# A change to a kernel

A Trainium2 kernel in Tile. Each change is traced through the code before it is run; then its result is given, and at the end why.

## The inputs

From the reference program:

~~~python
D_MODEL = 2048
BATCH = 1
SEQ = 512
DEPTH = 1
DEC_BATCH = 8
DEC_SEQ = 1
PAST_LEN = 256
PAGE_SIZE = 128
M_HEADS = 4
M_DK = 128
M_DV = 256
F_HEADS = 8
F_DH = 128
D_FF = 5632
CONV_W = 3
CHUNK = 128
Q_BLOCK = 128
NORM_EPS = 1e-6
M_QK = M_HEADS * M_DK
M_V = M_HEADS * M_DV
F_W = F_HEADS * F_DH
SPLIT_SIZES = (M_QK, M_QK, M_V, M_V, M_HEADS, M_HEADS, F_W, F_W, F_W, F_HEADS, D_MODEL, D_MODEL)
SPLIT_POINTS = tuple(sum(SPLIT_SIZES[:i + 1]) for i in range(len(SPLIT_SIZES) - 1))
P_IN = sum(SPLIT_SIZES)
IDX_M_FORGET = 5
IDX_F_FORGET = 9
kernel_name = 'hybrid_mlstm_fox_convffn_adaln_step'
~~~

The reference program's inputs, by name, type and shape:

~~~text
x_prompt: float32 [1, 512, 2048]
x_sample: float32 [8, 1, 2048]
c_prompt: float32 [1, 2048]
c_sample: float32 [8, 2048]
cache_k: float32 [1, 20, 128, 8, 128]
cache_v: float32 [1, 20, 128, 8, 128]
cache_logf: float32 [1, 20, 128, 8]
page_table: int32 [8, 2]
state_C: float32 [1, 8, 4, 256, 128]
state_n: float32 [1, 8, 4, 128]
state_m: float32 [1, 8, 4]
state_conv: float32 [1, 8, 2, 5632]
w_ada: float32 [1, 2048, 12288]
b_ada: float32 [1, 12288]
norm1_w: float32 [1, 2048]
w_in: float32 [1, 2048, 10256]
b_in: float32 [1, 10256]
m_hnorm_w: float32 [1, 1024]
f_qnorm_w: float32 [1, 128]
f_knorm_w: float32 [1, 128]
w_proj_a: float32 [1, 1024, 2048]
w_proj_b: float32 [1, 1024, 2048]
w_out: float32 [1, 2048, 2048]
norm2_w: float32 [1, 2048]
w_ffn_in: float32 [1, 2048, 11264]
conv_w: float32 [1, 3, 5632]
conv_b: float32 [1, 5632]
w_ffn_out: float32 [1, 5632, 2048]
~~~

## The kernel

This version passes the check below. Parts that the changes do not touch are left out, as marked.

~~~python
from contextlib import ExitStack
import numpy as np
import concourse.bass as bass
import concourse.tile as tile
from concourse import mybir
from concourse._compat import with_exitstack
from concourse.masks import make_identity
F32 = mybir.dt.float32
F32R = mybir.dt.float32r
BF16 = mybir.dt.bfloat16
I32 = mybir.dt.int32
AF = mybir.ActivationFunctionType
ALU = mybir.AluOpType
AX = mybir.AxisListType
P = 128
DM = 2048
KC = DM // P
SEQ = 512
NS = 8
N = SEQ + NS
HN = N // 2
# ... lines 22 to 27 left out
EPS = 1e-6
NEG = -1e30
NR = 6
NPRE = 11
NPH = 2
PRE_STEPS = 2
G_WAIT = 8
C_ADA = 0
# ... lines 36 to 45 left out
class Ordered:
    def __init__(self, tc, eng):
        self.tc, self.eng = tc, eng
    def __getattr__(self, op):
        return lambda *a, **k: self.tc.keep_in_program_order(getattr(self.eng, op)(*a, **k))
@with_exitstack
def tile_hybrid_step(ctx: ExitStack, tc: tile.TileContext, I, O):
    nc = tc.nc
    S, V, G, T = nc.scalar, nc.vector, nc.gpsimd, nc.tensor
    cp = ctx.enter_context(tc.tile_pool(name="cp", bufs=1))
    cm = tc.alloc_tile_pool(name="cm", bufs=1, side="right")
    wp = ctx.enter_context(tc.tile_pool(name="wp", bufs=2))
    hp = ctx.enter_context(tc.tile_pool(name="hp", bufs=2 * KC))
    sp = ctx.enter_context(tc.tile_pool(name="sp", bufs=33))
    tp = ctx.enter_context(tc.tile_pool(name="tp", bufs=4))
    pa = ctx.enter_context(tc.tile_pool(name="pa", bufs=2, space=bass.MemoryType.PSUM))
# ... lines 62 to 64 left out
    def nm(s):
        uid[0] += 1
        return f"{s}{uid[0]}"
    def const(shape, name, dt=F32):
        return cp.tile(shape, dt, tag=name, name=name)
    def mconst(shape, name, dt=F32):
        return cm.tile(shape, dt, tag=name, name=name)
    def st(name, dt=F32):
        return sp.tile([P, 528], dt, tag="s", name=nm(name))
    def pt(name, dt=F32):
        return sp.tile([P, 528], dt, tag="p", name=nm(name), bufs=8)
    def tiny(name):
        return tp.tile([P, 32], F32, tag="tiny", name=nm(name), bufs=12)
    def mm_ps(name):
        return pm.tile([P, 512], F32, tag="mm", name=nm(name))
    def acc_ps(name):
        return pa.tile([P, 2, 512], F32, tag="acc", name=nm(name))
    def dram(shape, name):
        return dp.tile(shape, F32, tag=nm(name), name=nm(name))
    def log_exp():
        tc.keep_in_program_order(S.preload_act_table_set("natural_log_exp_and_others"))
    def z2(t):
        return t[:, :N].rearrange("p (z n) -> p z n", z=2)
    ct = st("ct")[:, :KC * 9].rearrange("p (c n) -> p c n", c=KC)
    nc.sync.dma_start(ct, I["cT"])
    cs = const([P, KC, 32], "cs")
# ... lines 91 to 101 stand in the diff
    V.tensor_copy(identb, ident)
    ones = const([P, P], "ones")
    V.memset(ones, 1.0)
    mask_m = mconst([P, P], "mask_m")
    G.memset(mask_m, 0.0)
    G.affine_select(mask_m, mask_m, pattern=[[1, P]], compare_op=ALU.is_ge, fill=NEG,
                    base=0, channel_multiplier=-1)
    mask_f = mconst([P, P], "mask_f", BF16)
    G.memset(mask_f, 0.0)
    G.affine_select(mask_f, mask_f, pattern=[[-1, P]], compare_op=ALU.is_ge, fill=NEG,
                    base=0, channel_multiplier=1)
    tri = st("tri")
    G.memset(tri[:, :SEQ], 1.0)
    G.affine_select(tri[:, :SEQ], tri[:, :SEQ], pattern=[[1, SEQ]], compare_op=ALU.is_ge, fill=0.0,
                    base=0, channel_multiplier=-1)
    sv = const([P, C_ALL], "sv")
    S.dma_start(sv, I["small"])
# ... lines 119 to 121 left out
    V.tensor_copy(onesr, ones)
    sel = mconst([P, FH], "sel", F32R)
    V.tensor_tensor(sel, ident[:, :FH], ident[:, 32:32 + FH], op=ALU.add)
    def raw_tile():
        return wp.tile([P, 1024], F32, tag="raw", name=nm("raw"), bufs=8)
# ... lines 127 to 133 left out
    def wtwo(tiles, n):
        turn[0] += 1
        wh, wl = ((more[0] if more and turn[0] % 3 == 0 else wp).tile([P, 1024], F32R, tag=t, name=nm(t))
                  for t in ("wh", "wl"))
        m = n // len(tiles)
        for e, t in enumerate(tiles):
            o = slice(e * m, (e + 1) * m)
            S.copy(wh[:, o], t[:, :m])
            V.tensor_tensor(wl[:, o], t[:, :m], wh[:, o].bitcast(F32), op=ALU.subtract)
        return wh, wl
    def wsplit(src, raw=None):
        with tc.high_priority():
            return wtwo([raw or wraw(src)], src.shape[1])
    def on(f, *a):
        return lambda: f(*a)
# ... lines 149 to 151 left out
    def due():
        calls[0] += 1
        if pending and calls[0] % calls[2] < calls[1]:
            pending.pop(0)()
    def step():
        f = bg.pop(0) if bg else None
# ... lines 158 to 162 left out
    def dense(src, xs, name, raw=None):
        acc = acc_ps(name)
        K = len(xs)
        assert src.shape[1] == K * P
        if slow:
            slow.pop(0)()
        for k0 in range(0, K, 8):
            n = min(8, K - k0)
            due()
            wh, wl = wsplit(src[:, k0 * P:(k0 + n) * P], raw)
            for k in range(k0, k0 + n):
                xh, xl = xs[k]
                o = slice((k - k0) * P, (k - k0 + 1) * P)
                for i, (a, b) in enumerate(((wh, xh), (wh, xl), (wl, xh))):
                    for z in range(2):
                        T.matmul(acc[:, z, :HN], a[:, o], b[:, z * HN:(z + 1) * HN],
                                 start=(k == 0 and i == 0), stop=(k == K - 1 and i == 2))
                step()
        return acc[:, :, :HN]
    def split(pool, tag, src, name, n=N, eng=V):
        if pool is hp:
            hi = hp.tile([P, 528], F32R, tag="hl", name=nm(name + "h"))
            lo = hp.tile([P, 528], F32R, tag="hl", name=nm(name + "l"))
        else:
            hi, lo = st(name + "h", F32R), st(name + "l", F32R)
        S.copy(hi[:, :n], src[:, :n])
        eng.tensor_tensor(lo[:, :n], src[:, :n], hi[:, :n].bitcast(F32), op=ALU.subtract)
        return hi, lo
# ... lines 191 to 196 left out
    class Pair:
# ... lines 198 to 201 left out
        def load(self, *which):
            for i, j in which:
                self.s[i, j] = wraw(self.rows[i][:, j * 1024:(j + 1) * 1024])
# ... lines 205 to 210 left out
        def total(self, n):
            if n in self.made:
                return
            self.made.append(n)
            a, b = {1: ((1, 0), (1, 1)), 2: (1, (0, 0)), 4: ((0, 1), 2), 3: ((0, 0), (1, 0))}[n]
            out = []
            for u, v in zip(self.pieces(a), self.pieces(b)):
                t = pt("sw")
                V.tensor_tensor(t[:, :512], u, v, op=ALU.add)
                out.append(t)
            self.s[n] = out
        def split(self, n):
            src = {1: (0, 0), 2: (0, 1), 4: (1, 1), 5: 1, 6: 2, 3: 4, 7: 3}[n]
            whole = None if isinstance(src, int) or self.early == 1 else self.s[src]
            halves = self.pieces(src)
            self.w[n] = wtwo(halves if whole is None else [whole], 1024)
        def product(self, n):
            if n == 1:
                self.x, self.y, self.z = acc_ps("x")[:, 0, :HN], mm_ps("y")[:, :HN], mm_ps("z")[:, :HN]
            out = {1: self.x, 6: self.x, 7: self.x, 4: self.x, 5: self.y, 3: self.y, 2: self.z}[n]
            first = n in (1, 2, 5 if self.order == ORDER else 3)
            for k in range(8):
                three_of(out, self.w[n], k * P, self.X[n][k], first and k == 0, k == 7, skip_group_check=not first)
            del self.w[n]
        def ahead(self, r):
            if self.early == 2:
                for n in {-2: (1,), -1: (2,), 0: (4,), 1: (3,)}.get(r, ()):
                    self.total(n)
            if r + self.early < 7:
                self.split(self.order[r + self.early])
            if self.early == 1:
                for n in {-1: (1,), 0: (2,), 1: (4,), 2: (3,)}.get(r, ()):
                    self.total(n)
        def take(self, n):
            steady = self.order == ORDER
            if n == 1:
                self.tt = self.temp("tt")
                S.copy(self.tt[:, :HN], self.x)
            if n == (5 if steady else 3):
                S.copy(self.tt[:, HN:N], self.y)
            if n == 5 and not steady:
                V.tensor_tensor(self.tt[:, HN:N], self.y, self.tt[:, HN:N], op=ALU.subtract)
            if n == 6:
                self.tg = self.temp("tg")
                S.copy(self.tg[:, :HN], self.x)
# ... lines 256 to 263 left out
    def run_pairs(units, early, late, start=None):
        loads = {2: {1: ((0, 0),), 2: ((1, 0), (1, 1)), 5: ((0, 1),)},
                 1: {1: ((0, 0),), 3: ((1, 0), (1, 1)), 5: ((0, 1),)}}[early]
        for t in range(-early if start is None else start, 7 * len(units) + 5):
# ... lines 268 to 275 left out
            if nxt:
                if r in loads and now:
                    nxt.load(*loads[r])
# ... lines 279 to 284 left out
    eps = const([P, 1], "eps")
    V.memset(eps, EPS)
    def rsqrt(parts, scale, out=None, add=None):
        v, r, t = pt("rv"), out or st("rr"), pt("rt")
        o = slice(parts[0][1], parts[-1][2])
        for ps, a, b in parts:
            if add is None:
                S.activation(r[:, a:b], ps, AF.Ln, scale=scale, bias=eps)
                V.tensor_scalar(v[:, a:b], ps, scale, EPS, op0=ALU.mult, op1=ALU.add)
            else:
                V.scalar_tensor_tensor(v[:, a:b], ps, scale, add[:, a:b], op0=ALU.mult, op1=ALU.add)
        if add is not None:
            S.activation(r[:, o], v[:, o], AF.Ln)
        S.activation(r[:, o], r[:, o], AF.Exp, scale=-0.5)
        V.tensor_tensor(t[:, o], r[:, o], r[:, o], op=ALU.mult)
# ... lines 300 to 314 stand in the diff
        eng.tensor_tensor(lo[:, :N], src[:, :N], hi[:, :N].bitcast(F32), op=ALU.subtract)
        return hi, lo
    def sums_r(parts):
        ps = [mm_ps("ms") for _ in range(2)]
        for z in range(2):
            for i, t in enumerate(parts):
                T.matmul(ps[z][:, :HN], onesr, t[:, z * HN:(z + 1) * HN], start=(i == 0), stop=(i == 1))
        return [(ps[z][:, :HN], z * HN, (z + 1) * HN) for z in range(2)]
    def rows_r(src, n):
        t = st("rows", F32R)
        S.mul(t[:, :SEQ], tri[:, :SEQ], 0.0)
        S.copy(t[:n, :SEQ], src)
        V.tensor_tensor(t[32:32 + n, :SEQ], src, t[:n, :SEQ].bitcast(F32), op=ALU.subtract)
        return t
    def spread(rows, i, name):
        ps = mm_ps(name)
        T.matmul(ps, sel[:, i:i + 1].to_broadcast([P, P]), rows[:, :SEQ], start=True, stop=True)
        return ps
    ada = const([P, 96, 9], "ada")
    def ada_mm(ps, steps, pinned):
        for g, (k, w, first, last) in enumerate(steps):
            ins = T.matmul(ps[32 * g:32 * g + 32, :], cs[:, k, :], w, start=first, stop=last, tile_position=(0, 32 * g))
            if pinned and g == 0:
                tc.keep_in_program_order(ins)
    def ada_out(ps, n):
        sb = cm.tile([P, 512], F32, tag="ads", name=nm("ads"))
        tc.keep_in_program_order(S.copy(sb[:, :n * P], ps[:, :n * P]))
        return sb
    def ada_turn(sb, n):
        p2 = mm_ps("adq")
# ... lines 345 to 347 left out
    def wide(c, n):
        return sv[:, c:c + n].unsqueeze(2).to_broadcast([P, n, 9])
    def ada_add_one(c0, n, ncol):
        dst = ada[:, c0:c0 + n, :]
        V.tensor_scalar(dst, dst, 1.0, None, op0=ALU.add)
        V.tensor_tensor(dst, dst, wide(ncol, n), op=ALU.mult)
    class First:
        def __init__(self):
            self.todo = [(c0, n, k) for c0, n in phases for k in range(0, KC, 4 // n)]
            self.room = {"hl": 2 * KC, "s": 33 - KC - NPRE - 5}
            self.done = 0
            self.raws = {}
        def load(self, end=KC, n_max=99):
            while self.todo and n_max:
                n_max -= 1
                c0, n, k0 = self.todo[0]
                if c0 >= end:
                    return
                tag = "hl" if self.room["hl"] - 2 * (c0 - self.done) >= 2 else "s"
                if self.room[tag] < 2:
                    return
                self.todo.pop(0)
                self.room[tag] -= 2
                w, m = n * P, 4 // n
                for which in (SC1, SH1):
                    raw = (hp, sp)[tag == "s"].tile([P, 528], F32, tag=tag, name=nm("ar"))
                    r3 = raw[:, :m * w].rearrange("p (k c) -> p k c", k=m)
                    nc.sync.dma_start(r3, I["w_ada"][k0 * P:(k0 + m) * P, which * DM + c0 * P:which * DM + c0 * P + w]
                                      .rearrange("(k p) c -> p k c", p=P))
                    for i in range(m):
                        self.raws[c0, which, k0 + i] = (r3[:, i], tag if i == m - 1 else None)
        def part(self, c0, n, s):
            w = n * P
            if s == 0:
                self.ps = mm_ps("adp")
            steps = []
            for which in (SC1, SH1):
                for k in (2 * s, 2 * s + 1):
                    t, tag = self.raws.pop((c0, which, k))
                    if tag:
                        self.room[tag] += 1
                    steps.append((k, t, s == 0, s == KC // 2 - 1))
            ada_mm(self.ps[:, :w], steps, c0 > 0)
        def finish(self, c0, n):
            t = ada_turn(ada_out(self.ps, n), n)
            for i, which in enumerate((SC1, SH1)):
                d0 = which * 16 + c0
                dst = ada[:, d0:d0 + n, :]
                tc.keep_in_program_order(V.tensor_tensor(dst, t[:, :, 2 * i, :9], wide(C_ADA + d0, n), op=ALU.add))
                V.tensor_tensor(dst, t[:, :, 2 * i + 1, :9], dst, op=ALU.add)
            ada_add_one(SC1 * 16 + c0, n, C_N1 + c0)
            self.done = c0 + n
            self.room["hl"] -= 2 * n
            self.room["s"] += n
        def steps(self, c0, n):
            return [lambda s=s: self.part(c0, n, s) for s in range(KC // 2)] + [lambda: self.finish(c0, n)]
    def ada_steps(which):
        box = []
        col0 = which * DM
        def part(k):
            if k == 0:
                box.append(mm_ps("adp"))
            raw = [[wraw(I["w_ada"][i * P:(i + 1) * P, col0 + e * 1024:col0 + (e + 1) * 1024]) for e in range(2)]
                   for i in (k, k + 1)]
            for i in (k, k + 1):
                ada_mm(box[0], [(i, raw[i - k][g // 2][:, g % 2 * 512:(g % 2 + 1) * 512], i == 0, i == KC - 1)
                                for g in range(4)], False)
            if k == KC - 2:
                box.append(ada_out(box[0], 4))
        def last():
            t = ada_turn(box[1], 4)
            c0 = which * 16
            dst = ada[:, c0:c0 + 16, :].rearrange("p (g j) i -> p j g i", g=4)
            bias = wide(C_ADA + c0, 16).rearrange("p (g j) i -> p j g i", g=4)
            for j in range(4):
                V.tensor_tensor(dst[:, j], t[:, j, :, :9], bias[:, j], op=ALU.add)
            if which == SC2:
# ... lines 425 to 436 stand in the diff
        V.tensor_scalar(dst[:, c0:c1], src[:, c0:c1], ada[:, a, 0:1], None, op0=ALU.mult)
        if 1 in halves:
# ... lines 439 to 445 stand in the diff
    def load_group():
        if groups:
            c0, j0, m = groups.pop(0)
            raw = raw_tile()
# ... lines 450 to 514 stand in the diff
            for _ in range(PRE_STEPS):
                first.load()
            if j % m == 0:
# ... lines 518 to 541 stand in the diff
        wi[0] += 1
        if i < NPRE:
            return z2(pre[i]), pre[i], i
        return dense(I["w_in"][i], h, name), st(name), i
    NPG = 2
    ptb = mconst([P, NS * NPG], "ptb", I32)
    S.dma_start(ptb, I["page_table"].partition_broadcast(P))
    io = mconst([P, 1], "io", I32)
    tc.keep_in_program_order(G.iota(io, pattern=[[0, 1]], base=0, channel_multiplier=1))
    iof = mconst([P, 1], "iof")
    V.tensor_copy(iof, io)
    ptf = mconst([P, NS * NPG], "ptf")
    V.tensor_copy(ptf, ptb)
    V.tensor_scalar(ptf, ptf, float(P), iof, op0=ALU.mult, op1=ALU.add)
    idx_l = mconst([P, NS * NPG], "idx_l", I32)
    V.tensor_copy(idx_l, ptf)
    idx_h = []
    for e in range(2):
        t = mconst([P, NS * NPG], f"idxf{e}")
        V.tensor_scalar(t, ptf, 2.0, float(e), op0=ALU.mult, op1=ALU.add)
        ti = mconst([P, NS * NPG], f"idx{e}", I32)
        V.tensor_copy(ti, t)
        idx_h.append(ti)
    def gather(dst, src, idx):
        return G.indirect_dma_start(dst, None, src, bass.IndirectOffsetOnAxis(ap=idx, axis=0))
    lfg = mconst([P, NS * NPG, FH], "lfg")
    def lf_gather(i):
        tc.keep_in_program_order(gather(lfg[:, i, :], I["cache_logf"], idx_l[:, i:i + 1]))
    slow += [lambda i=i: lf_gather(i) for i in range(NS * NPG)]
    acc, gt, _ = w_in("gates")
    S.activation(z2(gt), acc, AF.Identity, bias=col(C_BG))
    ab, ge, gw, gq, lg = st("ab"), st("ge"), st("gw"), st("gq"), st("lg")
    S.activation(ab[:, :N], gt[:, :N], AF.Abs)
    S.activation(ge[:, :N], ab[:, :N], AF.Exp, scale=-1.0)
    V.tensor_scalar(ab[:, :N], ge[:, :N], 2.0, None, op0=ALU.add)
    S.activation(gq[:, :N], ab[:, :N], AF.Ln)
    S.activation(gq[:, :N], gq[:, :N], AF.Exp, scale=-1.0)
# ... lines 579 to 589 left out
    lt = mconst([P, NB, 40], "lt")
    aT = mconst([P, NB, MH], "aT")
    m0 = mconst([MH, NS], "m0")
    S.dma_start(m0, I["state_m"])
    n0 = mconst([P, MH, NS], "n0")
    S.dma_start(n0, I["state_n"])
    lfm = mconst([MH, NS], "lfm")
    V.tensor_copy(lfm, lg[32:32 + MH, SEQ:N])
    igs = mconst([MH, NS], "igs")
    V.tensor_copy(igs, gt[:MH, SEQ:N])
    lfx = mconst([FH, NS], "lfx")
    V.tensor_copy(lfx, lg[64:72, SEQ:N])
    msr = mconst([MH, NS], "msr")
    scr = mconst([MH, 3, NS], "scr")
    scb = mconst([P, MH, 3, NS], "scb")
    R = {}
    def g_turn():
        ps = mm_ps("ltp")
# ... lines 608 to 610 left out
    def g_cumsum():
        psf = mm_ps("F")
# ... lines 613 to 629 left out
        S.activation(m, m, AF.Exp, scale=-1.0)
# ... lines 631 to 636 left out
        ps = mm_ps("aTp")
# ... lines 638 to 642 left out
        V.tensor_tensor(msr, igs, lfm, op=ALU.subtract)
        V.tensor_tensor(msr, msr, m0, op=ALU.max)
        V.tensor_tensor(msr, msr, lfm, op=ALU.add)
# ... lines 646 to 652 left out
        ps = mm_ps("scb")
# ... lines 654 to 662 left out
    def m_proj(kind):
        acc, t, n = w_in("m" + kind)
# ... lines 665 to 693 left out
        ps = mm_ps("ST")
# ... lines 695 to 700 left out
        hi = st("dh", F32R)
        lo = hi[:, 256:] if w <= 256 else st("dl", F32R)
# ... lines 703 to 706 left out
        ps = mm_ps("qkt")
# ... lines 708 to 733 left out
        ps = mm_ps("vtp")
# ... lines 735 to 788 left out
        V.tensor_tensor(rd, rd, pse, op=ALU.max)
        S.activation(rd, rd, AF.Square, scale=EPS ** 0.5)
# ... lines 791 to 803 left out
        ps = mm_ps("ktp")
# ... lines 805 to 810 left out
        ps = mm_ps("Cp")
# ... lines 812 to 817 left out
    def m_tokens(H):
# ... lines 819 to 826 left out
        sq = [pt("sq") for _ in range(2)]
# ... lines 828 to 830 left out
        H.sq = parts_r(sq[0], V)
# ... lines 832 to 858 left out
    def w_gate(j, which):
        i = 1 + 24 + 24 + which * KC + j
        acc = dense(I["w_in"][i], h, "gate")
        sg = st("sgm")
        S.activation(z2(sg), acc, AF.Sigmoid, bias=col(C_BIN + i - 1))
# ... lines 864 to 880 left out
        V.tensor_tensor(b11, b11, b12, op=ALU.subtract)
        V.tensor_tensor(b12, b22, b12, op=ALU.subtract)
# ... lines 883 to 894 left out
    class GatePair(Pair):
# ... lines 896 to 906 left out
        def out(self, e):
            g = self.gates[e]
            parts = (self.tt[:, :HN], self.tg[:, :HN]) if e == 0 else (self.tg[:, HN:N], self.tt[:, HN:N])
# ... lines 910 to 935 left out
    class ValuePair(GatePair):
# ... lines 937 to 940 left out
        def out(self, e):
            hh = self.heads[e]
            parts = (self.tt[:, :HN], self.tg[:, :HN]) if e == 0 else (self.tg[:, HN:N], self.tt[:, HN:N])
# ... lines 944 to 966 left out
    for j in range(KC):
# ... lines 968 to 973 left out
        acc = dense(I["w_pa"][j], ya, "pa", raw=early.pop(j, None))
# ... lines 975 to 992 left out
    T, V, S = (Ordered(tc, e) for e in (T, V, S))
# ... lines 994 to 1000 left out
    T, V, S = nc.tensor, nc.vector, nc.scalar
# ... lines 1002 to 1028 left out
    def f_norm(t, nw, out):
        parts = sums_r(out.sq)
        r, u = st("rr"), pt("rt")
        for ps, a, b in parts:
# ... lines 1033 to 1035 left out
        for ps, a, b in parts:
# ... lines 1037 to 1050 left out
    def f_square(H, t):
        sq = pt("sq")
        S.activation(sq[:, :N], t[:, :N], AF.Square)
        H.sq = parts_r(sq, V)
    def f_values(H):
        ps = mm_ps("vtp")
# ... lines 1057 to 1065 left out
    def f_scores(H, i):
        n = (i + 1) * P
        ps = mm_ps("fS")
# ... lines 1069 to 1074 left out
        sm = tiny("sm")
# ... lines 1076 to 1085 left out
        ps = mm_ps("fPT")
# ... lines 1087 to 1089 left out
        H.pt[j] = split(sp, "s", ps, "fp", w)
# ... lines 1091 to 1104 left out
    def f_proj(H, i):
        wi[0] = 25 + 3 * H.i + i
        acc, t, n = w_in("fi")
        S.activation(z2(t), acc, AF.Identity, bias=col(C_BIN + n - 1))
# ... lines 1109 to 1116 left out
        ps = mm_ps("qSt")
# ... lines 1118 to 1129 left out
    def s_scores(i):
# ... lines 1131 to 1133 left out
        for g, kp in enumerate(kps):
            v.tensor_tensor(kp[:, :512], kp[:, :512], qb[:, :512], op=ALU.mult)
            v.tensor_reduce(sc[:, g, b, e * 4:e * 4 + 4], kp[:, :512].rearrange("p (h d) -> p h d", h=4),
                            axis=AX.X, op=ALU.add)
    def s_bias():
        V.tensor_tensor(sc, sc, sbias, op=ALU.add)
    def s_softmax():
        pqk = pt("pqk")[:, :64]
        V.tensor_tensor(pqk.rearrange("p (b e h) -> p e b h", b=NS, e=2), qS, kS, op=ALU.mult)
        ps = mm_ps("sS")
# ... lines 1144 to 1146 left out
        sm = tiny("smx")
# ... lines 1148 to 1153 left out
        ps = mm_ps("sPT")
# ... lines 1155 to 1181 left out
        ps = mm_ps("sOT")
# ... lines 1183 to 1195 left out
        H.i, H.p, H.pt = hh, [], {}
# ... lines 1197 to 1263 left out
        hi, lo = yf[hh]
# ... lines 1265 to 1268 left out
    def hl_parts(pool, tag, src, n=N):
        hi, lo = (pool.tile([P, 528], F32R, tag=tag, name=nm("mf")) for _ in range(2))
# ... lines 1271 to 1275 left out
        hi, lo = mX[1][i] = parts_of(st("mf", F32R))
# ... lines 1277 to 1297 left out
        hi, lo = mX[n][i] = parts_of(t)
        S.copy(hi, f)
        V.tensor_tensor(lo, f, hi.bitcast(F32), op=ALU.subtract)
# ... lines 1301 to 1313 left out
    class AddPair(Pair):
# ... lines 1315 to 1319 left out
        def add(self, e, z, t):
            x2, a = self.x2[e], self.which * 16 + self.c + e
            c0, c1 = z * HN, min(SEQ, z * HN + HN)
# ... lines 1323 to 1348 left out
    tot = []
    class WoPair(AddPair):
        which = G1
# ... lines 1352 to 1360 left out
        def done(self, e):
# ... lines 1362 to 1365 left out
            if tot:
                sq = pt("sq")
# ... lines 1368 to 1397 left out
    for n, j in enumerate(order):
        if n == KC - 3:
            early = {c: wraw(I["w_pb"][c]) for c in order[n:]}
        if n == KC - 2:
# ... lines 1402 to 1410 left out
            cf = tc.alloc_tile_pool(name="cf", bufs=1, side="right")
# ... lines 1412 to 1418 left out
        acc = dense(I["w_pb"][j], yf, "pb", raw=early.pop(j, None))
# ... lines 1420 to 1429 left out
        V.tensor_tensor(z2(mg[j]), acc, z2(mg[j]), op=ALU.mult)
# ... lines 1431 to 1440 left out
    def products(out, parts, k0, n, xs, zs, last):
        wh, wl = parts
# ... lines 1443 to 1449 left out
    raws = {}
    def load2(u, o, e):
        raws[u, o, e] = wraw(I["w_fi"][u + o * KF][:, e * 1024:(e + 1) * 1024])
    def parts2(u, o, e):
        return wtwo([raws.pop((u, o, e))], 1024)
    def cast2(u, o, e):
        turn[0] += 1
        wh, wl = ((cf if turn[0] % 3 == 0 else wp).tile([P, 1024], F32R, tag=t, name=nm(t)) for t in ("wh", "wl"))
# ... lines 1458 to 1460 left out
    def low2(w):
        wh, wl, raw = w
        V.tensor_tensor(wl, raw, wh.bitcast(F32), op=ALU.subtract)
        return wh, wl
    T, V, S = (Ordered(tc, e) for e in (T, V, S))
# ... lines 1466 to 1484 left out
        ps = mm_ps("ms")[:, :HN]
# ... lines 1486 to 1489 left out
        W2.tot = parts_r(tot.pop(), V)
# ... lines 1491 to 1500 left out
    def form():
# ... lines 1502 to 1504 left out
        return hp.tile([P, 528], F32R, tag="hl", name=nm("bf")) if in_hp else st("bf", F32R)
# ... lines 1506 to 1527 left out
    X = {n: [None] * 8 for n in range(1, 8)}
    hb = {}
    def features(e, z, between={}):
        c0, c2 = z * HN, (z + 1) * HN
        first = (e, z) == (0, 1)
# ... lines 1533 to 1546 left out
    acc = [[[t[:, z, :HN] for z in range(2)] for t in (acc_ps("fa"), acc_ps("fg"))]]
# ... lines 1548 to 1562 left out
        acc[f][0] = None
# ... lines 1564 to 1575 left out
        acc[f] = None
        G.dma_start(dff[f], c[:, :N])
    def sums_of(*which):
        parts = [(i, xa[i][:, :HN], xa[i][:, HN:N], xa[8 + i][:, :HN], xa[8 + i][:, HN:N]) for i in which]
# ... lines 1580 to 1588 left out
        src = [{5: xa[i][:, :HN], 7: xa[i][:, HN:N], 4: xa[8 + i][:, :HN], 6: xa[8 + i][:, HN:N]}[n] for i in range(8)]
# ... lines 1590 to 1638 left out
        X[1][i], X[2][i], X[3][i] = (parts_of(hb[q]) for q in ((i, 0), (8 + i, 0), (8 + i, 1)))
# ... lines 1640 to 1694 left out
    class Whole:
# ... lines 1696 to 1703 left out
            hi, lo = (hp.tile([P, 528], F32R, tag="hl", name=nm("fe")) if i < 2 else st("fe", F32R) for _ in range(2))
# ... lines 1705 to 1707 left out
        def load(self, c):
            if c < KC:
                self.raw[c] = wraw(I["w_fo"][c][:, self.f0 * P:(self.f0 + NR) * P])
        def split(self, c):
            if c < KC:
                self.w[c] = wtwo([self.raw.pop(c)], NR * P)
# ... lines 1714 to 1718 left out
        def out(self, c):
            t = pt("fo")
            acc = self.acc.pop(c)
# ... lines 1722 to 1753 left out
    def forms_of(f0):
        fX = {n: [None] * 8 for n in range(1, 8)}
        raw, b4 = {}, []
        def load(i):
            if i < 8:
                raw[i] = [pt("fr") for _ in range(2)]
                for t, f in zip(raw[i], (f0 + i, f0 + 8 + i)):
                    nc.sync.dma_start(t[:, :N], dff[f])
        def hl(n, i):
# ... lines 1763 to 1765 left out
        def one(i):
# ... lines 1767 to 1804 left out
        steps = [on(load, 0)]
        for i in range(8):
            steps += [on(one, i), on(two, i)]
        return fX, steps + [on(one, 8)], [on(last, j) for j in range(4)]
    class FoPair(AddPair):
        which = G2
        def __init__(self, c, f0, fX):
            super().__init__([I["w_fo"][c + e][:, f0 * P:(f0 + 16) * P] for e in range(2)], fX, ORDER, 2)
            self.c, self.end = c, f0 + 16 == KF
        def x2_tile(self):
            return hp.tile([P, 528], F32, tag="hl", name=nm("x2"))
# ... lines 1816 to 1825 left out
        def after(self, r):
            if r == 7:
                self.add(1, 0, self.x)
                self.out(1)
                self.__dict__.clear()
# ... lines 1831 to 1833 left out
    def rest_of(whole, units, last):
        for c in range(5, KC - 2):
            whole.turn(c)
            if c == KC - 4:
                units[0].load((0, 0), (1, 0), (1, 1))
        units[0].load((0, 1))
        late = {-2: on(whole.turn, KC - 2), -1: on(whole.turn, KC - 1)}
        late.update({r: on(lambda r: (r == 0 and whole.out(KC - 1), last[r]()), r) for r in range(4)})
        return late
    box = {}
    def g2_load(k):
        ts = box[k] = [(pt if k % 2 else st)("ar") for _ in range(4)]
        for g, t in enumerate(ts):
            nc.sync.dma_start(t[:, :512], I["w_ada"][k * P:(k + 1) * P, G2 * DM + g * 512:G2 * DM + (g + 1) * 512])
    def g2_product(k):
        if k == 0:
            box["ps"] = mm_ps("adp")
        for i in (k, k + 1):
            ada_mm(box["ps"], [(i, t[:, :512], i == 0, i == KC - 1) for t in box.pop(i)], False)
    def g2_out():
        box["sb"] = pt("ads")
        S.copy(box["sb"][:, :512], box.pop("ps"))
    def g2_turn():
        t = ada_turn(box.pop("sb"), 4)
        c0 = G2 * 16
        dst = ada[:, c0:c0 + 16, :].rearrange("p (g j) i -> p j g i", g=4)
        bias = wide(C_ADA + c0, 16).rearrange("p (g j) i -> p j g i", g=4)
        for j in range(4):
            V.tensor_tensor(dst[:, j], t[:, j, :, :9], bias[:, j], op=ALU.add)
        negative(G2)
    g2 = {}
    for k in range(0, KC, 2):
        t = 7 * (4 + 2 * k)
        g2.update({t + 1: on(g2_load, k), t + 2: on(g2_load, k + 1), t + 5: on(g2_product, k)})
    g2.update({7 * 36: g2_out, 7 * 36 + 2: g2_turn})
    units = [FfnPair(f) for f in range(3, KF)]
    units[0].load((0, 0), (1, 0), (1, 1), (0, 1))
# ... lines 1871 to 1878 left out
    X = xa = hb = acc = units = w = None
# ... lines 1880 to 1883 left out
    cf.release()
_OUTS = {
    "yT": [P, KC, N], "kT": [P, FH, N], "vT": [P, FH, N], "lf": [FH, N],
    "Cp": [MH, P, 257], "mp": [MH, 1], "Cs": [MH, 2, P, NS, P], "ns": [P, MH, NS], "ms": [MH, NS],
    "cvp": [P, KF, 2], "cvs": [P, KF, 2, NS],
}
def _pack(inp):
    a = {k: np.asarray(v) for k, v in inp.items()}
    f = np.float32
    def mt(w):
        k, m = w.shape
        return w.reshape(k // P, P, m // P, P).transpose(2, 1, 0, 3).reshape(m // P, P, k)
    x = np.concatenate([a["x_prompt"][0], a["x_sample"][:, 0]], 0)
# ... lines 1897 to 1902 stand in the diff
    gate = np.zeros((DM, P), f)
    bg = np.zeros((P,), f)
    for dst, src, n in ((0, 3072, 4), (32, 3076, 4), (64, 6152, 8)):
        gate[:, dst:dst + n] = wi[:, src:src + n]
        bg[dst:dst + n] = bi[src:src + n]
    order = []
    for h in range(MH):
        order += [h * 128, 512 + h * 128, 1024 + h * 256, 1152 + h * 256, 2048 + h * 256, 2176 + h * 256]
    for h in range(FH):
        order += [3080 + h * 128, 4104 + h * 128, 5128 + h * 128]
    order += [6160 + j * 128 for j in range(32)]
    cols = np.concatenate([np.arange(o, o + P) for o in order])
    d["w_in"] = np.concatenate([mt(gate), mt(wi[:, cols])], 0)
# ... lines 1916 to 1922 left out
    d["small"] = np.concatenate([
# ... lines 1924 to 1934 left out
    return {k: np.ascontiguousarray(v) for k, v in d.items()}
def _unpack(o):
    y = o["yT"].transpose(2, 1, 0).reshape(N, DM)
# ... lines 1938 to 1952 left out
    return tuple(np.ascontiguousarray(t) for t in out)
def kernel(**inputs):
# ... lines 1955 to 1958 left out
    I = {k: nc.dram_tensor("in_" + k, v.shape, mybir.dt.from_np(v.dtype), kind="ExternalInput").ap()
         for k, v in arrays.items()}
    O = {k: nc.dram_tensor("out_" + k, s, F32, kind="ExternalOutput").ap() for k, s in _OUTS.items()}
    with tile.TileContext(nc) as tc:
        tile_hybrid_step(tc, I, O)
    r = _run(nc, [{"in_" + k: v for k, v in arrays.items()}], core_ids=[0])
    return _unpack({k: r.results[0]["out_" + k] for k in _OUTS})
~~~

## The check

Each version is built for the chip and then run in the instruction-level simulator with its race detector on. The run must end, and the outputs must be finite and agree with the reference within bounds. A version can fail by a data race, a semaphore race, a deadlock, NaN or inf, wrong values, a read of memory that it has not written, or a refusal by the build. The simulator fills memory that was never written with NaN and refuses most reads of bytes that still belong to an earlier tile. Tile gives a tile its slot at its first write; tiles of one tag take their slots in the order in which the code first writes them, while other ready work may be reordered; a deadlock over slots is found when the kernel is built.

## Change 1, to the kernel above

~~~diff
--- before.py
+++ after.py
@@ -91,11 +91,9 @@
     V.memset(cs, 0.0)
     S.activation(cs[:, :, :9], ct, AF.Silu)
     log_exp()
-    xs = []
-    for c in range(KC):
-        t = st("x")
-        nc.sync.dma_start(t[:, :N], I["xT"][:, c, :])
-        xs.append(t)
+    xm = mconst([P, KC, NS], "xm")
+    nc.sync.dma_start(xm, I["xS"])
+    xs = [st("x") for _ in range(KC)]
     ident = const([P, P], "ident")
     make_identity(nc, ident)
     identb = mconst([P, P], "identb", BF16)
@@ -300,15 +298,6 @@
         V.scalar_tensor_tensor(t[:, o], t[:, o], -0.5, v[:, o], op0=ALU.mult, op1=ALU.mult)
         V.scalar_tensor_tensor(r[:, o], t[:, o], 1.5, r[:, o], op0=ALU.add, op1=ALU.mult)
         return r
-    def squares(tot, src, eng=G):
-        if tot is None:
-            tot = pt("tot")
-            S.activation(tot[:, :N], src, AF.Square)
-        else:
-            sq = pt("sq")
-            S.activation(sq[:, :N], src, AF.Square)
-            eng.tensor_tensor(tot[:, :N], tot[:, :N], sq[:, :N], op=ALU.add)
-        return tot
     def parts_r(src, eng=G):
         hi, lo = pt("hi", F32R), pt("lo", F32R)
         V.tensor_copy(hi[:, :N], src[:, :N])
@@ -425,12 +414,6 @@
                 ada_add_one(c0, 16, C_N2)
         return [on(part, k) for k in range(0, KC, 2)] + [last]
     SH1, SC1, G1, SH2, SC2, G2 = range(6)
-    def modulate_first(u, c, eng):
-        a, b = SC1 * 16 + c, SH1 * 16 + c
-        V.tensor_scalar(u[:, :SEQ], u[:, :SEQ], ada[:, a, 0:1], ada[:, b, 0:1], op0=ALU.mult, op1=ALU.add)
-        V.tensor_tensor(u[:, SEQ:N], u[:, SEQ:N], ada[:, a, 1:9], op=ALU.mult)
-        V.tensor_tensor(u[:, SEQ:N], u[:, SEQ:N], ada[:, b, 1:9], op=ALU.add)
-        return split(hp, "hl", u, "h", eng=eng)
     def scaled(dst, src, c, sc, halves=(0, 1)):
         a = sc * 16 + c
         c0, c1 = halves[0] * HN, min(SEQ, halves[-1] * HN + HN)
@@ -439,7 +422,6 @@
             V.tensor_tensor(dst[:, SEQ:N], src[:, SEQ:N], ada[:, a, 1:9], op=ALU.mult)
     phases = [(c0, NPH) for c0 in range(0, KC, NPH)]
     first = First()
-    first.load(NPH, 4)
     m = 8 // NPH
     groups = [(c0, j0, min(m, NPRE - j0)) for c0, _ in phases for j0 in range(0, NPRE, m)]
     raws = []
@@ -450,65 +432,183 @@
             nc.sync.dma_start(raw[:, :m * NPH * P].rearrange("p (j c) -> p j c", j=m),
                               I["w_in"][j0:j0 + m, :, c0 * P:(c0 + NPH) * P].rearrange("j p c -> p j c"))
             raws.append((raw, m))
+    def load_x(*cs):
+        for c in cs:
+            nc.sync.dma_start(xs[c][:, :N], I["xT"][:, c, :])
+    NRAW = 2 * NPH
+    first.load(NPH, 6)
+    load_x(0, 1)
     load_group()
     first.load(NPH)
-    for _ in range(3):
-        load_group()
-    first.load()
-    tot = None
-    for c in range(KC):
-        tot = squares(tot, xs[c][:, :N], V)
-    for f in first.steps(*phases[0])[:-1]:
+    load_group()
+    load_x(2, 3)
+    first.load(NRAW, 4)
+    load_group()
+    load_x(*range(4, 10))
+    first.load(NRAW)
+    def col_of(which, c):
+        return ada[:, which * 16 + c, 0:1]
+    sq = pt("sq")
+    S.activation(sq[:, :KC * NS], xm.rearrange("p c b -> p (c b)"), AF.Square)
+    sm = tiny("sm")
+    V.tensor_reduce(sm[:, :NS], sq[:, :KC * NS].rearrange("p (c b) -> p b c", c=KC), axis=AX.X, op=ALU.add)
+    ps = mm_ps("mq")
+    T.matmul(ps[:, :NS], ones, sm[:, :NS], start=True, stop=True)
+    sq = rsqrt([(ps[:, :NS], SEQ, N)], 1.0 / DM, pt("rq"))
+    V.tensor_tensor(xm, xm, sq[:, SEQ:N].unsqueeze(1).to_broadcast([P, KC, NS]), op=ALU.mult)
+    tot = pt("tot")
+    def square(c):
+        if c == 0:
+            S.activation(tot[:, :N], xs[c][:, :N], AF.Square)
+            return
+        sq = pt("sq")
+        S.activation(sq[:, :N], xs[c][:, :N], AF.Square)
+        V.tensor_tensor(tot[:, :N], tot[:, :N], sq[:, :N], op=ALU.add)
+    h = []
+    one = slice(N, N + 2)
+    def sample_parts(c, plain):
+        u, a, b = xs[c], SC1 * 16 + c, SH1 * 16 + c
+        V.tensor_tensor(u[:, SEQ:N], xm[:, c, :], ada[:, a, 1:9], op=ALU.mult)
+        if plain:
+            V.tensor_tensor(u[:, SEQ:N], u[:, SEQ:N], ada[:, b, 1:9], op=ALU.add)
+        else:
+            V.scalar_tensor_tensor(u[:, SEQ:N], u[:, SEQ:N], col_of(SH1, c), ada[:, b, 1:9],
+                                   op0=ALU.subtract, op1=ALU.add)
+            V.tensor_copy(u[:, one], col_of(SH1, c).to_broadcast([P, 2]))
+    def raw_high(c):
+        h.append([hp.tile([P, 528], F32R, tag="hl", name=nm("h" + e)) for e in "hl"])
+        S.activation(h[c][0][:, :SEQ], xs[c][:, :SEQ], AF.Identity, scale=col_of(SC1, c))
+        sample_parts(c, False)
+        S.copy(h[c][0][:, SEQ:N + 2], xs[c][:, SEQ:N + 2])
+    def raw_low(c):
+        (hi, lo), u = h[c], xs[c]
+        V.scalar_tensor_tensor(lo[:, :SEQ], u[:, :SEQ], col_of(SC1, c), hi[:, :SEQ].bitcast(F32),
+                               op0=ALU.mult, op1=ALU.subtract)
+        V.tensor_tensor(lo[:, SEQ:N + 2], u[:, SEQ:N + 2], hi[:, SEQ:N + 2].bitcast(F32), op=ALU.subtract)
+    square(0)
+    square(1)
+    w_first = wtwo([raws.pop(0)[0]], m * NPH * P)
+    for f in first.steps(*phases[0]):
         f()
-    r1 = rsqrt(sums_r(parts_r(tot, V)), 1.0 / DM)
-    w_first = wtwo([raws.pop(0)[0]], m * NPH * P)
-    h = []
-    def normed(c0, n):
-        for c in range(c0, c0 + n):
-            ins = V.tensor_tensor(xs[c][:, :N], xs[c][:, :N], r1[:, :N], op=ALU.mult)
-            if c >= NPH:
-                tc.keep_in_program_order(ins)
-    def first_chunks(c0, n):
-        for c in range(c0, c0 + n):
-            h.append(modulate_first(xs[c], c, V))
-    normed(*phases[0])
-    first.finish(*phases[0])
-    first_chunks(*phases[0])
+    load_group()
+    first.load(NRAW)
+    load_x(*range(10, KC))
+    T, V, S = (Ordered(tc, e) for e in (T, V, S))
+    for c in range(NPH):
+        raw_high(c)
+    for c in range(NPH):
+        raw_low(c)
     pre = [None] * NPRE
+    shp = tiny("shp")[:, :2 * NPRE].rearrange("p (i j) -> p i j", i=2)
+    R1 = {}
+    def norm_sums():
+        hi, lo = pt("hi", F32R), pt("lo", F32R)
+        S.copy(hi[:, :N], tot[:, :N])
+        V.tensor_tensor(lo[:, :N], tot[:, :N], hi[:, :N].bitcast(F32), op=ALU.subtract)
+        R1["sums"] = hi, lo
+    def norm_logs():
+        R1["sums"] = parts = sums_r(R1["sums"])
+        R1["r"], R1["u"], R1["n"] = r, u, n = st("rr"), pt("rt"), pt("rn")
+        for ps, a, b in parts:
+            S.activation(r[:, a:b], ps, AF.Ln, scale=1.0 / DM, bias=eps)
+        S.activation(r[:, :N], r[:, :N], AF.Exp, scale=-0.5)
+        S.activation(u[:, :N], r[:, :N], AF.Square, scale=(0.5 / DM) ** 0.5)
+        S.mul(n[:, :N], r[:, :N], -1.0)
+        for ps, a, b in parts:
+            V.scalar_tensor_tensor(u[:, a:b], ps, EPS * DM, u[:, a:b], op0=ALU.add, op1=ALU.mult)
+    def norm_root():
+        V.scalar_tensor_tensor(R1["r"][:, :N], R1["u"][:, :N], 1.5, R1["n"][:, :N], op0=ALU.subtract, op1=ALU.mult)
+    def norm_x(c):
+        V.tensor_tensor(xs[c][:, :SEQ], xs[c][:, :SEQ], R1["r"][:, :SEQ], op=ALU.mult)
     def mod_x(c):
-        u, a, b = xs[c], SC1 * 16 + c, SH1 * 16 + c
-        V.tensor_scalar(u[:, :SEQ], u[:, :SEQ], ada[:, a, 0:1], ada[:, b, 0:1], op0=ALU.mult, op1=ALU.add)
-        V.tensor_tensor(u[:, SEQ:N], u[:, SEQ:N], ada[:, a, 1:9], op=ALU.mult)
-        V.tensor_tensor(u[:, SEQ:N], u[:, SEQ:N], ada[:, b, 1:9], op=ALU.add)
+        u = xs[c]
+        if c < NRAW + 2 * NPH:
+            S.activation(u[:, :SEQ], u[:, :SEQ], AF.Identity, scale=col_of(SC1, c), bias=col_of(SH1, c))
+        else:
+            V.tensor_scalar(u[:, :SEQ], u[:, :SEQ], col_of(SC1, c), col_of(SH1, c), op0=ALU.mult, op1=ALU.add)
+        sample_parts(c, True)
     def mod_high(c):
-        hi, lo = (hp.tile([P, 528], F32R, tag="hl", name=nm("h" + e)) for e in "hl")
-        S.copy(hi[:, :N], xs[c][:, :N])
-        h.append((hi, lo))
+        h.append([hp.tile([P, 528], F32R, tag="hl", name=nm("h" + e)) for e in "hl"])
+        S.copy(h[c][0][:, :N], xs[c][:, :N])
     def mod_low(c):
         hi, lo = h[c]
         V.tensor_tensor(lo[:, :N], xs[c][:, :N], hi[:, :N].bitcast(F32), op=ALU.subtract)
-    def norm_x(c):
-        V.tensor_tensor(xs[c][:, :N], xs[c][:, :N], r1[:, :N], op=ALU.mult)
+    def pre_scale(eng, j):
+        eng.tensor_tensor(pre[j][:, :SEQ], pre[j][:, :SEQ], R1["r"][:, :SEQ], op=ALU.mult)
+    def shifts():
+        V.tensor_tensor(shp[:, 0], shp[:, 0], shp[:, 1], op=ALU.add)
+    again = {}
+    def whole_sum(c):
+        hi, lo = h[c]
+        u = again[c] = pt("hu")
+        V.tensor_tensor(u[:, :N], hi[:, :N].bitcast(F32), lo[:, :N].bitcast(F32), op=ALU.add)
+        V.tensor_tensor(u[:, :SEQ], u[:, :SEQ], R1["r"][:, :SEQ], op=ALU.mult)
+    def whole_high(c):
+        S.activation(h[c][0][:, :N], again[c][:, :N], AF.Identity, bias=col_of(SH1, c))
+    def whole_low(c):
+        hi, lo = h[c]
+        V.scalar_tensor_tensor(lo[:, :N], again.pop(c)[:, :N], col_of(SH1, c), hi[:, :N].bitcast(F32),
+                               op0=ALU.add, op1=ALU.subtract)
     def next_group():
         load_group()
         if raws:
             raw, k = raws.pop(0)
             ready.append(wtwo([raw], k * NPH * P))
     ready = [w_first]
-    T, V, S = (Ordered(tc, e) for e in (T, V, S))
+    tail = None
     for i, (c0, n) in enumerate(phases):
-        todo = {1: [next_group], 4: [next_group], 8: [next_group]}
+        todo = {j: [] for j in range(NPRE)}
+        def put(j, f, *a):
+            todo[j].append(on(f, *a))
         visits, steps = {}, []
+        if tail is not None:
+            put(0, mod_low if c0 >= NRAW else raw_low, tail)
+            tail = None
+        if i == 0:
+            for j, c in ((0, 2), (0, 3), (4, 4), (5, 5), (6, 6), (6, 7), (7, 8), (7, 9)):
+                put(j, square, c)
+        if i == 1:
+            for j, c in ((0, 10), (2, 11), (2, 12), (3, 13), (3, 14), (5, 15)):
+                put(j, square, c)
+            put(5, norm_sums)
+            put(6, norm_logs)
+            put(7, norm_root)
+        for j in (1, 4, 8):
+            put(j, next_group)
         if i + 1 < len(phases):
             a, b = range(c0 + n, c0 + 2 * n)
             steps = first.steps(c0 + n, n)
-            v0, v1 = {0: (3, 7), 1: (3, 6)}.get(i, (1, 4))
+            v0, v1 = {0: (3, 8), 1: (5, 8), 2: (3, 6), 3: (2, 5)}.get(i, (1, 4))
             visits = {v0: 4, v1: 4}
-            for j, f, c in ((0, norm_x, a), (2, norm_x, b), (v1 + 1, mod_x, a), (v1 + 2, mod_x, b), (9, mod_low, a),
-                            (10, mod_low, b)):
-                todo.setdefault(j, []).append(on(f, c))
-            todo[v1 + 1].append(on(mod_high, a))
-            todo[v1 + 2].append(on(mod_high, b))
+            if c0 + n < NRAW:
+                put(v1 + 1, raw_high, a)
+                put(v1 + 2, raw_high, b)
+                put(v1 + 2, raw_low, a)
+                tail = b
+            else:
+                put(8 if i == 1 else 0, norm_x, a)
+                put(8 if i == 1 else 2, norm_x, b)
+                for j, c in ((v1 + 1, a), (v1 + 2, b)):
+                    put(j, mod_x, c)
+                    put(j, mod_high, c)
+                put(max(9, v1 + 2), mod_low, a)
+                if i == 1:
+                    tail = b
+                else:
+                    put(10, mod_low, b)
+        if i == 1:
+            put(9, pre_scale, G, 1)
+            put(10, shifts)
+        if i == 2:
+            for j in range(NPRE):
+                if j not in (1, 4, 8, 10):
+                    put(j, pre_scale, V, j)
+                elif j > 1:
+                    put(j - 3, pre_scale, G, j)
+        if 3 <= i < 3 + NRAW:
+            put(3, whole_sum, i - 3)
+            put(3, whole_high, i - 3)
+            put(7, whole_low, i - 3)
         for j in range(NPRE):
             for _ in range(visits.get(j, 0)):
                 steps.pop(0)()
@@ -518,24 +618,32 @@
                 wh, wl = ready.pop(0)
             if visits and j == v1 + 1:
                 steps.pop()()
-            for f in todo.get(j, ()):
+            for f in todo[j]:
                 f()
             acc = acc_ps("pre")
-            for k in range(n):
+            kinds = ((wh, 0), (wl, 0), (wh, 1)) if j == 0 and i < 3 else ((wh, 0), (wh, 1), (wl, 0))
+            passes = [(k, e) for e in kinds for k in range(n)] if j == 0 and i < 3 else [(k, e) for k in range(n) for e in kinds]
+            more_cols = 2 if c0 < NRAW else 0
+            for q, (k, (w, e)) in enumerate(passes):
                 o = (j % m * n + k) * P
-                for e, (a, b) in enumerate(((wh, h[c0 + k][0]), (wh, h[c0 + k][1]), (wl, h[c0 + k][0]))):
-                    for z in range(2):
-                        T.matmul(acc[:, z, :HN], a[:, o:o + P], b[:, z * HN:(z + 1) * HN],
-                                 start=(k == 0 and e == 0), stop=(k == n - 1 and e == 2))
+                for z in range(2):
+                    c1 = HN + z * more_cols
+                    T.matmul(acc[:, z, :c1], w[:, o:o + P], h[c0 + k][e][:, z * HN:z * HN + c1],
+                             start=(q == 0), stop=(q == len(passes) - 1))
+            if c0 < NRAW:
+                S.copy(shp[:, i, j:j + 1], acc[:, 1, HN:HN + 1])
             acc = acc[:, :, :HN]
             if i == 0:
                 pre[j] = st("pre")
                 S.copy(z2(pre[j]), acc)
+            elif i == 2:
+                V.scalar_tensor_tensor(z2(pre[j]), acc, shp[:, 0, j:j + 1], z2(pre[j]), op0=ALU.add, op1=ALU.add)
             else:
                 V.tensor_tensor(z2(pre[j]), acc, z2(pre[j]), op=ALU.add)
         assert not steps
     T, V, S = nc.tensor, nc.vector, nc.scalar
-    xs = wh = wl = None
+    xs = xm = wh = wl = w = kinds = passes = w_first = tot = sq = None
+    R1.clear()
     wi = [0]
     def w_in(name):
         i = wi[0]
@@ -1897,6 +2005,7 @@
     c = np.concatenate([a["c_prompt"], a["c_sample"]], 0)
     d = {}
     d["xT"] = x.T.reshape(KC, P, N).transpose(1, 0, 2)
+    d["xS"] = np.ascontiguousarray(d["xT"][:, :, SEQ:])
     d["cT"] = c.T.reshape(KC, P, 9).transpose(1, 0, 2)
     d["w_ada"] = a["w_ada"][0]
     wi, bi = a["w_in"][0], a["b_in"][0]
~~~

### Trace

1. Inventory, in diff order.
 - Prologue: the 16 "x" loads become bare `st("x")` tiles. New `xm` [P,16,8] is loaded from `I["xS"]`.
 - `squares` and `modulate_first` go. The early `first.load(NPH, 4)` goes.
 - Setup: `load_x` in pieces; sample norm through `sq`, `sm` (tag "tiny"), PSUM "mq" (tag "mm"); `square`, `sample_parts`, `raw_high`, `raw_low`.
 - New `shp`, a "tiny" tile viewed as [P,2,11]. `norm_sums`, `norm_logs`, `norm_root`, `pre_scale`, `shifts`, `whole_*`.
 - Phase loop: new `put` table, new matmul passes with 2 extra columns, `S.copy` into `shp`, an add with `shp` at i == 2.
 - Host: `d["xS"]`.

2. Constants: N = 520, HN = 260, KC = 16, NPH = 2, so 8 phases with c0 = 0, 2, ..., 14. NPRE = 11, NRAW = 4, m = 4. Phases i = 0 and 1 have c0 < NRAW and use raw (unnormalised) prompt columns.

3. Are all `xs` loaded before use? `load_x(0, 1)`, `load_x(2, 3)`, `load_x(*range(4, 10))` and `load_x(*range(10, KC))` cover 0..15 exactly once. The last stands before the phase loop, while `square(10)` is put at i == 1. The loads close it; the host writes `xS` as `d["xT"][:, :, SEQ:]`, shape [128,16,8], matching `xm`.

4. Sample norm. `sm[:, :NS]` is written by the reduce and read by `T.matmul(ps[:, :NS], ones, sm[:, :NS], ...)`. `rsqrt` with part (ps, 512, 520) touches columns 512..519 of v, r, t only, and `xm` is multiplied by `sq[:, SEQ:N]`, the same 8 columns. Operands: at most one tensor input from PSUM in each V instruction. Nothing is missing there.

5. Extra columns. With z = 1, c1 = 262, so the matmul reads h columns 260..521. Does anything write 520 and 521? `V.tensor_copy(u[:, one], ...)` writes u[520:522], `S.copy(h[c][0][:, SEQ:N + 2], ...)` writes hi, and `raw_low` writes lo over `SEQ:N + 2`. Output 262 fp32 is 1048 bytes, inside one 2 KiB bank; the Trainium skill's PSUM page limits a matmul output to one bank. Each z has its own bank and `start=(q == 0)` comes first in each, so the zero regions do not disturb one another.

6. Algebra of the raw chunks. Prompt column: W(x·a). Sample: `(u - sh0) + b`, giving W(xm·a + b − sh0). Column 520: W·sh0. Scaling prompt columns by r and then adding W·sh0 to every column gives the wanted result for both. The formula is consistent, so long as `shp[:, 0, j]` holds the sum over phases 0 and 1 when i == 2 reads it.

7. Norm order in phase 1: squares end at j = 5 with chunk 15, then `norm_sums` follows in the same list; `norm_logs` at 6; `norm_root` at 7 computes (u − 1.5)(−r) = r(1.5 − u), where u = 0.5·r²·(sum/DM + EPS). That is the Newton step. `norm_x(4)` and `norm_x(5)` are put at 8, after it. Chunks 2 and 3 are squared at i = 0, j = 0, before `raw_high` overwrites their sample columns at j = 9 and 10. Sound.

8. `pre_scale`. j = 1 goes to G at i = 1, j = 9, after pre[1] took its phase-1 sum at j = 1. In i = 2, V covers 0,2,3,5,6,7,9 at their own j; G covers 4,8,10 at 1,5,7. All 11 are scaled once before their i == 2 add. Operands are SBUF, legal for GpSimd.

9. Now `shp`. Who writes it? Only `if c0 < NRAW: S.copy(shp[:, i, j:j + 1], acc[:, 1, HN:HN + 1])`, after the matmuls of trip (i, j). Columns: i = 0 fills 0..10, i = 1 fills 11..21. There is no memset of `shp`.

10. Who reads it? `shifts`: `V.tensor_tensor(shp[:, 0], shp[:, 0], shp[:, 1], op=ALU.add)`, all 11 columns of each half, placed by `put(10, shifts)` under `if i == 1`. Is column 21 written before? Run trip i = 1, j = 10: `for f in todo[j]: f()` comes first and emits `shifts`. After it come `acc = acc_ps("pre")`, the matmuls, and only then `S.copy(shp[:, 1, 10:11], ...)`. Earlier trips j = 0..9 wrote columns 11..20. Column 21 has no writer at that point.

11. Could scheduling repair this? Tile takes dependencies from the order of the code: the later copy becomes a write after the read, so it waits for `shifts`. The copy cannot move ahead. Could an old tile's value lie there? `shp` has tag "tiny" with 12 slots, and the printed earlier user of the tag is `sm`, which wrote 8 columns. Column 21 of the slot has no printed writer, so the read meets unwritten memory on every schedule.

12. Consequence: `shp[:, 0, 10]` becomes NaN in the simulator, and at i == 2, j = 10 the add of `shp[:, 0, 10:11]` carries it into all of pre[10]. Even with a harmless value there, phase 1's W·sh0 for j = 10 would be missing from pre[10]. The first event is the unwritten read itself, at `shifts`.

13. Remaining places, briefly. `whole_*` for chunks 0..3 runs at i = 3..6, after h's raw use; sample columns get sh0 back by `bias=col_of(SH1, c)`. `tail` = 3 then 5 is consumed at j = 0 of the next phase with `raw_low` and `mod_low` respectively. "s" slots: 16 x + 11 pre + `tri` + `rr` = 29, plus `ct` at the start, within 33. No other fault shows on the printed lines.

14. Weighing: the only fault found is certain on all schedules. `shifts` is emitted one trip too early for its last column and reads `shp[:, 1, 10]` before its copy. The forecast is a failure by a read of never-written memory, with NaN in pre[10] as the effect that would follow.

Verdict before the run: it reads memory that it has not written, or goes out of bounds (chance of passing: 4 in 100).

### Result

The version read memory that it had not written, or went out of bounds.

~~~text
RuntimeError: Attempt to read data for sbuf tensor shp72_311 (id: 86) accessed memory that's partially uninitialized
~~~

## Trying a fix

Step 10 found this fault. The message's tensor `shp72_311` (id 86) is the tile `shp`; its uninitialized part is column 21, that is `shp[:, 1, 10]`, which `put(10, shifts)` has read before its copy. The sum must follow that copy and precede the first add at i == 2.

~~~diff
--- before.py
+++ after.py
@@ -599,6 +599,6 @@
         if i == 1:
             put(9, pre_scale, G, 1)
-            put(10, shifts)
         if i == 2:
+            put(0, shifts)
             for j in range(NPRE):
                 if j not in (1, 4, 8, 10):
~~~

At i == 2, j == 0 all 22 columns have their copies behind them, and `shifts` is emitted before the trip's matmuls and its add, the first reader of `shp[:, 0, 0:1]`. `shifts` now depends on the last phase-1 copy, which depends only on earlier work, so no cycle arises. No tile or slot is added. The risk left is a second fault among slots or left-out lines that the early stop hid. Chance of passing: 86 in 100.

The patched version passed the check.

The pass confirms that `shifts` at the start of i == 2 finds every column written. The patched version was not run on a chip. The patch cures the fault and gives up no part of the change; no other place shows the same slip. The forecast calls the add "the first reader of `shp[:, 0, 0:1]`", but `shifts` reads it earlier; the add is the first reader of the finished sum.

## Why change 1 failed

The deciding rule comes from the code: in each trip `for f in todo[j]: f()` runs before that trip's matmuls and copy, and Tile takes its dependencies from that order. Before the change there was no such sum to place: `modulate_first` and `mod_x` added the shift to each chunk before its matmuls.

By the code, a chip would be harmed too (not run): whatever the column held would be added to every column of `pre[10]`, and the shift product of chunks 2 and 3 for j = 10 would be lost.

The trace in hindsight. The forecast before the run was right. Steps 9 and 10 decided it, and step 11 excluded a rescue by scheduling. The NaN in step 12 was an effect that the run never reached.

Step 13 has an incomplete count: "16 x + 11 pre + `tri` + `rr` = 29" omits the "s" tiles that `First.load` may draw. `room["s"]` starts at 33 − 16 − 11 − 5 = 1 and `finish` adds 2 per phase, so 29 is not the full demand; the pass of the patched version settles the doubt over space. Step 9 names the copy as the only writer, although `shifts` also writes `shp[:, 0]`; that leaves column 21 without a writer all the same. The claim in step 11 that column 21 of the slot had no earlier writer rests on printed users only.

To carry over. Where a tile is filled one column per loop trip and a queued function reduces all of it, check whether the functions of the last trip run before or after that trip's own write.
